# Attention value products taken two units at a time, with a new staging buffer for the transposed probabilities

A Trainium2 kernel in raw Bass, reviewed for correctness before it was run.

## The reference

~~~python
import jax, jax.numpy as jnp
from jax import lax
import numpy as np
D_MODEL = 1024
BATCH = 1
SEQ = 256
DEPTH = 2
GRID_W = 64
CTX_LEN = 256
N_HEADS = 8
N_KV_HEADS = 2
HEAD_DIM = 64
GROUP = N_HEADS // N_KV_HEADS
WINDOW = 128
BLOCK = 128
ROPE_BASE = 10000.0
ROPE_FREQS = HEAD_DIM // 4
CONF_W = 256
CONF_K = 31
SC_W = 256
SC_K = 3
FN_W = 256
FN_GROUPS = 4
FN_GROUP_W = FN_W // FN_GROUPS
N_BRANCH = 4
Q_W = N_HEADS * HEAD_DIM
KV_W = N_KV_HEADS * HEAD_DIM
IN_SIZES = (Q_W, KV_W, KV_W, 2 * CONF_W, SC_W, SC_W, SC_W, FN_W, N_BRANCH * D_MODEL)
IN_W = Q_W + 2 * KV_W + 2 * CONF_W + 3 * SC_W + FN_W + N_BRANCH * D_MODEL
D_FF = 2816
FFN_K = 3
EPS = 1e-6
NEG_INF = -1e30
kernel_name = "hybrid_parallel_mixer_dit_block"
def split_cols(p, sizes):
    idx = []
    acc = 0
    for n in sizes[:-1]:
        acc += n
        idx.append(acc)
    return jnp.split(p, idx, axis=-1)
def rms_norm(x, g):
    xf = x.astype(jnp.float32)
    y = xf * lax.rsqrt(jnp.mean(xf * xf, axis=-1, keepdims=True) + EPS)
    return (y * g.astype(jnp.float32)).astype(x.dtype)
def layer_norm(x, g, b):
    xf = x.astype(jnp.float32)
    mu = jnp.mean(xf, axis=-1, keepdims=True)
    xc = xf - mu
    var = jnp.mean(xc * xc, axis=-1, keepdims=True)
    y = xc * lax.rsqrt(var + EPS) * g.astype(jnp.float32) + b.astype(jnp.float32)
    return y.astype(x.dtype)
def adaln(cvec, w, b):
    m = jax.nn.silu(cvec) @ w + b
    return [t[..., None, :] for t in jnp.split(m, 6, axis=-1)]
def modulate(h, shift, scale):
    return h * (1 + scale) + shift
def dwconv(x, w, b=None):
    k, ch = w.shape
    pad = (k - 1) // 2
    y = lax.conv_general_dilated(
        x, w[:, None, :].astype(x.dtype), window_strides=(1,), padding=[(pad, pad)],
        dimension_numbers=("NWC", "WIO", "NWC"), feature_group_count=ch)
    if b is not None:
        y = y + b.astype(x.dtype)
    return y
def axial_rope_tables(n_tokens):
    rows = n_tokens // GRID_W
    r = jnp.repeat(jnp.arange(rows), GRID_W)
    col = jnp.tile(jnp.arange(GRID_W), rows)
    inv = ROPE_BASE ** (-jnp.arange(ROPE_FREQS, dtype=jnp.float32) / ROPE_FREQS)
    ang = jnp.stack([r, col], axis=-1).astype(jnp.float32)[:, :, None] * inv
    return jnp.cos(ang)[:, None, :, None, :], jnp.sin(ang)[:, None, :, None, :]
def apply_rope(x, cos, sin):
    b, s, h, _ = x.shape
    xs = x.astype(jnp.float32).reshape(b, s, h, 2, 2, ROPE_FREQS)
    rot = jnp.stack([-xs[..., 1, :], xs[..., 0, :]], axis=-2)
    return (xs * cos + rot * sin).reshape(b, s, h, HEAD_DIM).astype(x.dtype)
def attend_with_sink(q, k, v, sink, mask):
    s = jnp.einsum("bqhgd,bkhd->bhgqk", q, k, preferred_element_type=jnp.float32) * (HEAD_DIM ** -0.5)
    if mask is not None:
        s = jnp.where(mask, s, NEG_INF)
    sk = sink.astype(jnp.float32)[None, :, :, None, None]
    m = jnp.maximum(jnp.max(s, axis=-1, keepdims=True), sk)
    p = jnp.exp(s - m)
    denom = jnp.sum(p, axis=-1, keepdims=True) + jnp.exp(sk - m)
    return jnp.einsum("bhgqk,bkhd->bqhgd", (p / denom).astype(v.dtype), v)
def windowed_latent_attention(q, k, v, kc, vc, sink):
    b, s = q.shape[:2]
    nb = s // BLOCK
    band = BLOCK + 2 * WINDOW
    def bands(t):
        tp = jnp.pad(t, ((0, 0), (WINDOW, WINDOW), (0, 0), (0, 0)))
        tb = tp.reshape(b, nb + 2, BLOCK, N_KV_HEADS, HEAD_DIM)
        tb = jnp.concatenate([tb[:, :-2], tb[:, 1:-1], tb[:, 2:]], axis=2)
        return jnp.moveaxis(tb, 1, 0)
    qb = jnp.moveaxis(q.reshape(b, nb, BLOCK, N_KV_HEADS, GROUP, HEAD_DIM), 1, 0)
    rel = jnp.arange(band)[None, :] - WINDOW - jnp.arange(BLOCK)[:, None]
    in_win = jnp.abs(rel) <= WINDOW
    kpos = jnp.arange(nb)[:, None] * BLOCK - WINDOW + jnp.arange(band)[None, :]
    valid = in_win[None] & ((kpos >= 0) & (kpos < s))[:, None, :]
    ctx_ok = jnp.ones((BLOCK, kc.shape[1]), dtype=bool)
    def one_block(args):
        qi, ki, vi, mi = args
        kk = jnp.concatenate([ki, kc], axis=1)
        vv = jnp.concatenate([vi, vc], axis=1)
        mm = jnp.concatenate([mi, ctx_ok], axis=1)
        return attend_with_sink(qi, kk, vv, sink, mm)
    out = lax.map(one_block, (qb, bands(k), bands(v), valid))
    return jnp.moveaxis(out, 0, 1).reshape(b, s, Q_W)
def local_branches(p_conf, p_b, p_c, p_x, p_fn, conf_dw_w, conf_dw_b, conf_ln_g, conf_ln_b, sc_w):
    a, g = jnp.split(p_conf, 2, axis=-1)
    u = dwconv(a * jax.nn.sigmoid(g), conf_dw_w, conf_dw_b)
    y_conf = jax.nn.silu(layer_norm(u, conf_ln_g, conf_ln_b))
    y_sc = p_b * dwconv(p_c * p_x, sc_w)
    bsz, n = p_fn.shape[:2]
    f = p_fn.astype(jnp.float32).reshape(bsz, n, FN_GROUPS, FN_GROUP_W)
    y_fn = jnp.fft.fft2(f, axes=(1, 3), norm="ortho").real.astype(p_fn.dtype).reshape(bsz, n, FN_W)
    return y_conf, y_sc, y_fn
def merge_branches(ys, p_gate, w_brs, w_out):
    gates = jnp.split(jax.nn.sigmoid(p_gate), N_BRANCH, axis=-1)
    m = gates[0] * (ys[0] @ w_brs[0])
    for g, y, w in zip(gates[1:], ys[1:], w_brs[1:]):
        m = m + g * (y @ w)
    return m @ w_out
def mixer_output(p, y_attn, conf_dw_w, conf_dw_b, conf_ln_g, conf_ln_b, sc_w, w_brs, w_out):
    y_conf, y_sc, y_fn = local_branches(p[3], p[4], p[5], p[6], p[7],
                                        conf_dw_w, conf_dw_b, conf_ln_g, conf_ln_b, sc_w)
    return merge_branches((y_attn, y_conf, y_sc, y_fn), p[8], w_brs, w_out)
def conv_ffn(h, w_up, dw_w, dw_b, w_down):
    a, b = jnp.split(h @ w_up, 2, axis=-1)
    return (jax.nn.silu(dwconv(a, dw_w, dw_b)) * b) @ w_down
def setup_inputs(seed: int = 0) -> dict:
    key = jax.random.key(seed)
    ks = jax.random.split(key, 25)
    D = D_MODEL
    def nrm(k, shape, s):
        return jax.random.normal(k, shape, jnp.float32) * s
    return {
        "x": nrm(ks[0], (BATCH, SEQ, D), 1.0),
        "c": nrm(ks[1], (BATCH, D), 1.0),
        "ctx": nrm(ks[2], (BATCH, CTX_LEN, D), 1.0),
        "c_ctx": nrm(ks[3], (D,), 1.0),
        "w_ada": nrm(ks[4], (DEPTH, D, 6 * D), 0.5 * D ** -0.5),
        "b_ada": nrm(ks[5], (DEPTH, 6 * D), 0.02),
        "g_mix": 1.0 + nrm(ks[6], (DEPTH, D), 0.02),
        "w_in": nrm(ks[7], (DEPTH, D, IN_W), D ** -0.5),
        "attn_sink": nrm(ks[8], (DEPTH, N_HEADS), 1.0),
        "conf_dw_w": nrm(ks[9], (DEPTH, CONF_K, CONF_W), CONF_K ** -0.5),
        "conf_dw_b": nrm(ks[10], (DEPTH, CONF_W), 0.02),
        "conf_ln_g": 1.0 + nrm(ks[11], (DEPTH, CONF_W), 0.02),
        "conf_ln_b": nrm(ks[12], (DEPTH, CONF_W), 0.02),
        "sc_w": nrm(ks[13], (DEPTH, SC_K, SC_W), SC_K ** -0.5),
        "w_br_attn": nrm(ks[14], (DEPTH, Q_W, D), Q_W ** -0.5),
        "w_br_conf": nrm(ks[15], (DEPTH, CONF_W, D), CONF_W ** -0.5),
        "w_br_sconv": nrm(ks[16], (DEPTH, SC_W, D), SC_W ** -0.5),
        "w_br_fourier": nrm(ks[17], (DEPTH, FN_W, D), FN_W ** -0.5),
        "w_out": nrm(ks[18], (DEPTH, D, D), D ** -0.5),
        "g_ffn": 1.0 + nrm(ks[19], (DEPTH, D), 0.02),
        "w_up": nrm(ks[20], (DEPTH, D, 2 * D_FF), D ** -0.5),
        "ffn_dw_w": nrm(ks[21], (DEPTH, FFN_K, D_FF), FFN_K ** -0.5),
        "ffn_dw_b": nrm(ks[22], (DEPTH, D_FF), 0.02),
        "w_down": nrm(ks[23], (DEPTH, D_FF, D), D_FF ** -0.5),
        "g_final": 1.0 + nrm(ks[24], (D,), 0.02),
    }
def reference(x, c, ctx, c_ctx, w_ada, b_ada, g_mix, w_in, attn_sink, conf_dw_w, conf_dw_b,
              conf_ln_g, conf_ln_b, sc_w, w_br_attn, w_br_conf, w_br_sconv, w_br_fourier, w_out,
              g_ffn, w_up, ffn_dw_w, ffn_dw_b, w_down, g_final):
    b, s = x.shape[:2]
    lc = ctx.shape[1]
    cos, sin = axial_rope_tables(s)
    for l in range(DEPTH):
        last = l == DEPTH - 1
        sh1, sc1, gt1, sh2, sc2, gt2 = adaln(c, w_ada[l], b_ada[l])
        csh1, csc1, cgt1, csh2, csc2, cgt2 = adaln(c_ctx, w_ada[l], b_ada[l])
        sink = attn_sink[l].reshape(N_KV_HEADS, GROUP)
        w_brs = (w_br_attn[l], w_br_conf[l], w_br_sconv[l], w_br_fourier[l])
        hx = modulate(rms_norm(x, g_mix[l]), sh1, sc1)
        hc = modulate(rms_norm(ctx, g_mix[l]), csh1, csc1)
        px = split_cols(hx @ w_in[l], IN_SIZES)
        q = apply_rope(px[0].reshape(b, s, N_HEADS, HEAD_DIM), cos, sin)
        k = apply_rope(px[1].reshape(b, s, N_KV_HEADS, HEAD_DIM), cos, sin)
        v = px[2].reshape(b, s, N_KV_HEADS, HEAD_DIM)
        if last:
            kc, vc = jnp.split(hc @ w_in[l][:, Q_W:Q_W + 2 * KV_W], 2, axis=-1)
        else:
            pc = split_cols(hc @ w_in[l], IN_SIZES)
            kc, vc = pc[1], pc[2]
        kc = kc.reshape(b, lc, N_KV_HEADS, HEAD_DIM)
        vc = vc.reshape(b, lc, N_KV_HEADS, HEAD_DIM)
        y_attn = windowed_latent_attention(q, k, v, kc, vc, sink)
        x = x + gt1 * mixer_output(px, y_attn, conf_dw_w[l], conf_dw_b[l], conf_ln_g[l],
                                   conf_ln_b[l], sc_w[l], w_brs, w_out[l])
        if not last:
            qc = pc[0].reshape(b, lc, N_KV_HEADS, GROUP, HEAD_DIM)
            yc_attn = attend_with_sink(qc, kc, vc, sink, None).reshape(b, lc, Q_W)
            ctx = ctx + cgt1 * mixer_output(pc, yc_attn, conf_dw_w[l], conf_dw_b[l], conf_ln_g[l],
                                            conf_ln_b[l], sc_w[l], w_brs, w_out[l])
        x = x + gt2 * conv_ffn(modulate(rms_norm(x, g_ffn[l]), sh2, sc2),
                               w_up[l], ffn_dw_w[l], ffn_dw_b[l], w_down[l])
        if not last:
            ctx = ctx + cgt2 * conv_ffn(modulate(rms_norm(ctx, g_ffn[l]), csh2, csc2),
                                        w_up[l], ffn_dw_w[l], ffn_dw_b[l], w_down[l])
    return rms_norm(x, g_final)
_drawn_inputs = setup_inputs
def setup_inputs(seed=0):
    import zlib
    import numpy as np
    out = dict(_drawn_inputs(seed))
    spreads = {}
    factors = {'ctx': 3.307,
     'g_mix': 4.827,
     'attn_sink': 8.0,
     'conf_dw_b': 64.0,
     'conf_ln_g': 200.0,
     'conf_ln_b': 200.0,
     'g_ffn': 20.199,
     'ffn_dw_b': 29.533,
     'g_final': 23.077}
    for name, (base, spread) in spreads.items():
        noise = np.random.default_rng([zlib.crc32(name.encode()), seed]).standard_normal(out[name].shape)
        drawn = base * np.exp(spread * noise) if base else spread * noise
        out[name] = __import__('jax').numpy.asarray(drawn.astype(out[name].dtype))
    for name, factor in factors.items():
        out[name] = (out[name] * factor).astype(out[name].dtype)
    return out
~~~

## The kernel before

This version passed the check below.

Parts that the change does not touch are left out, as marked.

~~~python
from contextlib import ExitStack
import concourse.bass as bass
from concourse import mybir
F32 = mybir.dt.float32
F32R = mybir.dt.float32r
BF16 = mybir.dt.bfloat16
ALU = mybir.AluOpType
ACT = mybir.ActivationFunctionType
AX = mybir.AxisListType
P = 128
D = 1024
DEPTH = 2
SEQ = 256
CTX = 256
KD = D // P
N_HEADS = 8
HEAD = 64
Q_W, KV_W = 512, 128
CONF_W, CONF_K = 256, 31
SC_W, SC_K = 256, 3
FN_W = 256
D_FF = 2816
HALF_FF = D_FF // 2 // P
EPS = 1e-6
NT = SEQ + CTX
PAD = (CONF_K - 1) // 2
SLOTS = 4
AHEAD = 3
TAPS = 2 * CONF_K
POOL_STEPS = 2 * CONF_K
WAVES = 4 * 33
ADA_A, ADA_B = 16, 32
ADA_L = ADA_A + ADA_B
PHASES = [("in", 18, 8), ("fn", 8, 10), ("sc", 8, 10), ("at", 12, 8), ("cf", 8, 10), ("out", 8, 8),
          ("up0", 22, 8), ("dn0", 8, HALF_FF), ("up1", 22, 8), ("dn1", 8, HALF_FF)]
START, SIZE, LEN = {}, [], {}
# ... lines 37 to 40 left out
PER_LAYER = len(SIZE)
DN_LAST = HALF_FF
START_LAST, LEN_LAST = dict(START), dict(LEN)
# ... lines 44 to 47 left out
TOTAL = len(SIZE)
# ... lines 49 to 58 left out
FINISH = 2
ADA_START = {2: START["in"] + 1, 3: START["in"] + 9, 4: START["at"] + 5, 5: START["at"] + 13,
             8: START["up0"] + 2, 9: START["up0"] + 10, 6: START["dn0"],
             7: START["up1"], 10: START["up1"] + 8, 11: START["up1"] + 16}
ORDER = sorted(ADA_START, key=ADA_START.get)
FIRST_SLOTS = 6
FIRST_LEAD = AHEAD + 1
FIRST_LAG = [0, 0, 1, 2]
FIRST_AT = [0, 1, 2, 3]
FIRST_TILES = 2
LAST_LATE, LAST_LAG = ("dn0", "dn1"), 3
POS = {_g: _p for _p, _g in enumerate(ORDER)}
REDUCE = {START["in"] + 16 if _g == 2 else ADA_START[_g] + 10 + (4 <= _g < 8) + (_g == 5): _g for _g in ADA_START}
ADA_END = {ADA_START[_g] + 8: _g for _g in ADA_START}
ADA_AT = {ADA_START[_g] + _k: 8 * _g + _k for _g in ADA_START for _k in range(8)}
assert len(ADA_AT) == DEPTH * ADA_L - ADA_A and max(REDUCE) < PER_LAYER - 1
ROPE_AT = [{5: 0, 6: 1, 7: 2, 8: 3, 15: 4}, {8: 0, 9: 1, 10: 2, 11: 3, 15: 4}]
SWAP_AT = [{8: 0, 9: 1, 10: 2, 11: 3, 18: 4}, {8: 0, 9: 1, 10: 2, 11: 3, 20: 4}]
FILLS = []
# ... lines 78 to 81 left out
PLACE = {_f: _p for _p, _f in enumerate(FILLS)}
# ... lines 83 to 89 left out
AT_ORDER = [(0, 0), (0, 1), (1, 0), (1, 1), (0, 2), (2, 0), (2, 1), (1, 2), (3, 0), (3, 1), (2, 2), (3, 2)]
# ... lines 91 to 97 left out
NVEC = _at
VEC_EARLY = VEC["g_ffn"]
# ... lines 100 to 104 left out
NMAT = _at
SQUARED = {1: 0, 2: 8, 3: 16, 4: 23}
SUMMED = {1: 0, 2: 7, 3: 14, 4: 20}
MEAN_IN, SPREAD_IN = 5, 10
# ... lines 109 to 136 left out
def program(nc, io):
    ctx = ExitStack()
    with ctx:
# ... lines 140 to 150 left out
        SLOT = HALF_FF * P
# ... lines 152 to 156 left out
        X = place("X", [KD, NT])
        h_off = top[0]
        h_hi = place("h_hi", [KD, NT], F32R)
        h_lo = place("h_lo", [KD, NT], F32R)
        y_off = top[0]
        y_hi = place("y_hi", [8, NT], F32R)
        y_lo = place("y_lo", [8, NT], F32R)
        yc_hi = place("yc_hi", [2, NT], F32R)
        yc_lo = place("yc_lo", [2, NT], F32R)
        top[0] = max(top[0], y_off + 4 * (16 * NT + 2 * NT + 2 * 2 * (SEQ + 2)))
        q_off = top[0]
        q = place("q", [4, NT])
# ... lines 169 to 174 left out
        prob2 = place("prob", [2, NT])
        probT = place("probT", [2, NT])
        sqb = place("sqb", [NT])
        sqa_off = top[0]
# ... lines 179 to 185 left out
        nsink = place("nsink", [DEPTH * N_HEADS])
        small = place("small", [2, 6, 2])
        band = at("band", [3, P], BF16, top[0])
        top[0] += 2 * 3 * P
        root_col = place("root_col", [NT // P])
        spare = place("spare", [1])
        q_hi = place("q_hi", [2, P], F32R)
        q_lo = place("q_lo", [2, P], F32R)
        ada_part = place("ada_part", [2, P * KD // 32])
        row_sum = place("row_sum", [4])
        row_root = place("row_root", [2, 2])
        assert top[0] <= nc.sbuf_usable_end, (top[0], nc.sbuf_usable_end)
        gate_rows, g_rows = ada_sum[:, 0, :], ada_sum[:, 1, :]
        mg_hi = at("mg_hi", [KD, NT], F32R, y_off)
        mg_lo = at("mg_lo", [KD, NT], F32R, y_off + 4 * KD * NT)
        assert y_off + 4 * NT * 2 * HALF_FF <= t_off
        hid_hi = at("hid_hi", [HALF_FF, NT], F32R, y_off)
        hid_lo = at("hid_lo", [HALF_FF, NT], F32R, y_off + 4 * HALF_FF * NT)
        k_lo = at("k_lo", [NT], F32R, k_off)
        k_hi = at("k_hi", [NT], F32R, sqa_off)
        x_in = at("x_in", [KD, NT], F32, q_off)
        ada_first = at("ada_first", [FIRST_SLOTS, KD, 2 * P], F32, y_off)
        assert y_off + 4 * FIRST_SLOTS * KD * 2 * P <= q_off + 4 * 5 * NT
        pc = at("pc", [2, NT], F32, y_off + 4 * 16 * NT)
        cx = at("cx", [2, 2, SEQ + 2], F32, y_off + 4 * 18 * NT)
        tmp = [at(f"tmp{b}", [NT], F32, t_off + 4 * NT * b) for b in range(2)]
        sig = [at(f"sig{b}", [NT], F32, t_off + 4 * NT * (2 + b)) for b in range(2)]
        f_upper = [sqa[:, 0:SEQ], sqa[:, SEQ:2 * SEQ]]
        swap = [sig[j // 2][:, SEQ * (j % 2):SEQ * (j % 2 + 1)] for j in range(4)] + [sqa[:, 0:SEQ]]
        qsig = [q[:, b, :] for b in range(2)]
        gtmp = [at(f"gtmp{b}", [NT], F32, sum_off + 4 * NT * b) for b in range(2)]
        gsig = [at(f"gsig{b}", [NT], F32, sum_off + 4 * NT * (2 + b)) for b in range(2)]
        assert 4 * NT * 4 <= 4 * 2 * KD * P
        y_out = at("y_out", [2, D], F32, h_off + 4 * KD * NT)
        psA = [ctx.enter_context(nc.psum_tensor(f"psA{b}", [P, 512], F32)) for b in range(4)]
        psB = [ctx.enter_context(nc.psum_tensor(f"psB{b}", [P, 512], F32)) for b in range(4)]
        def reduce_bank(n):
            if n < START["fn"]:
                return psB[0]
            return psB[n % 2 + (2 if START["cf"] <= n < START["out"] else 0)]
        spread_bank = [psB[3], psB[0]]
        out_bank = psB[2]
        last_bank = [psB[2], psB[1]]
        def gate_bank(layer, n):
            return psA[2 * layer + n % 2]
        def mix_bank(layer, n):
            return psB[1] if layer and n % 2 else psB[3]
        def turn_bank(layer, half):
            return psB[0 if layer else half]
        def score_bank(layer, half):
# ... lines 236 to 238 left out
        def sem(name):
            return ctx.enter_context(nc.semaphore(name))
# ... lines 241 to 265 left out
        s_mm, negm, expd, den, pn, t_mm, pt, o_mm, o_head, o_rest = map(sem, (
            "s_mm", "negm", "expd", "den", "pn", "t_mm", "pt", "o_mm", "o_head", "o_rest"))
        k_head, k_rest, q_head, q_rest = map(sem, ("k_head", "k_rest", "q_head", "q_rest"))
        tap, ln_mean, ln_xc, ln_sq, ln_var, ln_root, ln_inv, ln_n, ln_silu, ln_head, ln_rest = map(sem, (
# ... lines 270 to 303 left out
        def odd_apart(bank):
            return bank[:, 0:SEQ].rearrange("p (odd n) -> p odd n", odd=2)
        def in_turn(y, c, s):
            return y[:, c, s * SEQ:(s + 1) * SEQ].rearrange("p (n odd) -> p odd n", odd=2)
        def batches(layer):
            return [(s, qi, t) for qi in range(2) for t in range(4) for s in range(streams(layer))]
        NB = [len(batches(0)), len(batches(1))]
        B0 = [0, NB[0]]
        def at_place(layer, place, late):
            count, every = NB[layer], 1 + layer
            k, odd = divmod(place - late, every)
            return k if odd == 0 and 0 <= k < count else None
        def halves_at(layer, place, late):
            if layer == 0:
                return [(place - late, half) for half in range(2)] if 0 <= place - late < NB[0] else []
            k, half = divmod(place - late, 2)
            return [(k, half)] if 0 <= k < NB[1] else []
        LATE = [{"turn": 1, "value": 2}, {"turn": 2, "value": 4}]
        PLACES = [18, 19]
        def wide(layer, k):
            return (4 if batches(layer)[k][0] == 0 else 2) * P
        block = ctx.enter_context(nc.Block())
        @block.sync
        def _(sp):
            def slot_free(p, shift=0):
                if p >= SLOTS:
                    item, m = FILLS[p - SLOTS]
                    if item == "w":
                        sp.wait_ge(rest_done, m + 1 + shift)
                    else:
                        sp.wait_ge(ada_acc, ADA_STEPS[m])
            def load_ada(a):
                p = PLACE[("ada", a)]
                slot_free(p)
                sp.dma_start(raw[:, p % SLOTS, 0:KD * P], io["w_ada"][a]).then_inc(raw_full[p % SLOTS], 16)
            for j, (o, n) in enumerate(((0, 2), (2, 2), (4, 2), (6, 1), (7, 1))):
                sp.dma_start(X[:, o:o + n, :], io["x"][:, o:o + n, :]).then_inc(x_full[j], 16)
            sp.dma_start(mat[:, 0:MAT["chan"]], io["mat"][:, 0:MAT["chan"]]).then_inc(mats_in, 16)
            for c in range(KD):
                if c >= FIRST_SLOTS:
                    sp.wait_ge(first_mm, c - FIRST_SLOTS + 1)
                sp.dma_start(ada_first[:, c % FIRST_SLOTS, :, :].rearrange("p k n -> p (k n)"), io["w_first"][c])\
                    .then_inc(first_in[c], 16)
# ... lines 347 to 362 left out
            for layer in range(DEPTH):
                for name, _, tiles in PHASES:
# ... lines 365 to 387 left out
                    if layer == 0 and name == "cf":
                        sp.wait_ge(chunk_done, START["fn"] + 1)
                        sp.wait_ge(tap, CONF_K)
                        sp.wait_ge(tap_pool, POOL_STEPS)
                        sp.wait_ge(o_mm, NB[0])
                        sp.wait_ge(evac, START["at"] + LEN["at"])
                        sp.dma_start(x_in[:, :, :], io["x"]).then_inc(x_again, 16)
# ... lines 395 to 404 left out
        def _(pool):
# ... lines 406 to 408 left out
            pool.tensor_tensor(w_lo[:, 0, FIRST_TILES * P:KD * P], raw[:, 0, FIRST_TILES * P:KD * P],
                               w_hi[:, 0, FIRST_TILES * P:KD * P].bitcast(F32), ALU.subtract).then_inc(first_low, 1)
            pool.wait_ge(first_mm, KD)
            pool.memset(cx[:, :, :, :], 0.0).then_inc(pads, 1)
            for layer in range(DEPTH):
# ... lines 414 to 417 left out
                S = streams(layer)
                T = SEQ * S
# ... lines 420 to 443 left out
                for j in range(CONF_K):
                    w = V("conf_w", TAPS * layer + CONF_K + j)
                    src = glu[:, 1, 0:S, j:j + SEQ]
                    if j == 0:
                        pool.tensor_scalar(dst, src, w, V("conf_b", 2 * layer + 1), ALU.mult, ALU.add)\
                            .then_inc(tap_pool, 2)
                        continue
                    pool.wait_ge(tap_pool, c0 + 2 * j)
                    pool.tensor_scalar(part, src, w, 0.0, ALU.mult, ALU.add).then_inc(tap_pool, 1)
                    pool.wait_ge(tap_pool, c0 + 2 * j + 1)
                    pool.tensor_tensor(dst, dst, part, ALU.add).then_inc(tap_pool, 1)
                def add(n, idx, o, src):
# ... lines 456 to 490 left out
        def _(pe):
# ... lines 492 to 703 left out
            for layer in range(DEPTH):
                n0 = layer * PER_LAYER
                T = SEQ * streams(layer)
# ... lines 707 to 730 left out
                for idx in range(AHEAD if layer else FIRST_LEAD, LEN["in"]):
# ... lines 732 to 744 left out
                    if idx == 15:
# ... lines 746 to 748 left out
                        mm.then_inc(v_mm, 1)
                un, b0 = batches(layer), B0[layer]
                def scores(k):
                    s, qi, t = un[k]
                    k0, nk = (0, 4) if s == 0 else (2, 2)
                    q0 = SEQ * s + P * qi
                    if k == 0:
                        pe.wait_ge(k_rest, layer + 1)
# ... lines 757 to 759 left out
                    else:
                        pe.wait_ge(expd, 3 * (b0 + k - 1) + 2)
                    pe.wait_ge(q_rest, b0 + k + 1)
                    b = (b0 + k) % 2
                    if s == 0:
                        for half in range(2):
                            pe.matmul(score_bank(layer, half)[:, (1 - qi) * P:(2 - qi) * P], band[:, 2, :],
                                      band[:, qi, :], start=True, stop=False, skip_group_check=True)
                    for part, (qs, ks) in enumerate(((q_hi, k_hi), (q_hi, k_lo), (q_lo, k_hi))):
                        for half in range(2):
                            rows = slice(64 * half, 64 * half + 64)
                            mm = pe.matmul(score_bank(layer, half)[:, 0:nk * P], qs[rows, b, :],
                                           ks[rows, k0 * P:(k0 + nk) * P], start=(s == 1 and part == 0),
                                           stop=(part == 2), skip_group_check=(s == 0))
                            if part == 2:
                                mm.then_inc(s_mm, 1)
                def turn(k, half):
                    pe.wait_ge(pn, 2 * (b0 + k) + half + 1)
                    if layer:
                        pe.wait_ge(pt, 2 * (b0 + k) + half)
                    elif k:
                        pe.wait_ge(pt, 2 * (k - 1) + half + 1)
                    for b in range(wide(layer, k) // P):
                        mm = pe.transpose(turn_bank(layer, half)[:, b * P:(b + 1) * P],
                                          prob2[:, half, b * P:(b + 1) * P], M("ident"))
                    mm.then_inc(t_mm, 1)
                def values(k):
                    s, qi, t = un[k]
                    k0, nk = (0, 4) if s == 0 else (2, 2)
                    pe.wait_ge(pt, 2 * (b0 + k) + 2)
                    if b0 + k:
                        pe.wait_ge(o_rest, b0 + k)
                    for b in range(nk):
                        for half in range(2):
                            mm = pe.matmul(out_bank[64 * half:64 * half + 64, 0:P],
                                           v[:, k0 + b, 64 * half:64 * half + 64],
                                           probT[:, half, b * P:(b + 1) * P], start=(b == 0), stop=(b == nk - 1))
                    mm.then_inc(o_mm, 1)
                def attend(place):
                    k = at_place(layer, place, 0)
                    if k is not None:
                        scores(k)
                    k = at_place(layer, place, LATE[layer]["value"])
                    if k is not None:
                        values(k)
                    for k, half in halves_at(layer, place, LATE[layer]["turn"]):
                        turn(k, half)
                def merge(st, hi, lo, tiles, place, mix, wait):
                    pe.wait_ge(rest_done, st.n + 1)
                    reduce_in_front(st)
                    from_h(st, T, gate_bank(layer, st.n)[:, 0:T]).then_inc(gated, 1)
                    reduction_read(st)
                    if place is not None:
                        attend(place)
                    for sem_, count in wait:
                        pe.wait_ge(sem_, count)
                    for c in range(tiles):
                        mm = product(mix[:, 0:T], st, KD + c, hi[:, c, 0:T], lo[:, c, 0:T],
                                     c == 0, c == tiles - 1)
                    mm.then_inc(chunk_done, 1)
                for idx in range(LEN["fn"]):
                    st = Step(n0 + START["fn"] + idx, idx)
                    pe.wait_ge(sigd, 34 * layer + 2 + max(idx - 1, 0))
                    pe.wait_ge(evac, n0 + LEN["in"] - (2 if idx == 0 else 0))
                    merge(st, y_hi[:, 0:2, :], y_lo[:, 0:2, :], 2, idx, mix_bank(layer, st.n),
                          [(fn_rest, fc0 + 2 * streams(layer)), (evac, st.n - layer)])
                for idx in range(LEN["sc"]):
                    st = Step(n0 + START["sc"] + idx, idx)
                    pe.wait_ge(sigd, 34 * layer + 2 + 8 + idx - 1)
                    merge(st, y_hi[:, 2:4, :], y_lo[:, 2:4, :], 2, 8 + idx, mix_bank(layer, st.n),
                          [(sc_rest, 2 * layer + 2), (evac, st.n - layer)])
                m0 = n0 + START["at"]
                for idx in range(LEN["at"]):
# ... lines 833 to 835 left out
                    if part < 2:
                        if group == 0:
                            pe.wait_ge(sigd, 34 * layer + 17 + part)
                        elif group == 1:
                            pe.wait_ge(expd, 3 * (b0 + len(un)))
                        else:
                            pe.wait_ge(sigd, 34 * layer + 18 + 2 * (group - 2) + part + 1)
# ... lines 843 to 850 left out
                    else:
                        if group == 0:
                            pe.wait_ge(o_rest, b0 + len(un))
                            pe.wait_ge(evac, m0)
                        elif group == 1:
# ... lines 856 to 964 left out
        def _(act):
            def head(st, tiles):
# ... lines 967 to 977 left out
                s = (st.n + AHEAD) % SLOTS
                act.activation(w_hi[:, s, 0:tiles * P], raw[:, r, 0:tiles * P], ACT.Copy).then_inc(head_done, 1)
            def size(st, layer, name):
                return SIZE[START[name]] if st.i is not None else SIZE[min(st.n + AHEAD, TOTAL - 1)]
# ... lines 982 to 1051 left out
            for c in range(KD):
                act.wait_ge(first_mm, c + 1)
                if c >= 2:
                    act.wait_ge(first_turn, c - 1)
                act.activation(ada_sum[:, c % 2, 0:2 * P], psB[1][:, 0:2 * P], ACT.Copy).then_inc(first_row, 1)
                if c == 0:
                    act.wait_ge(first_raw, 16)
# ... lines 1059 to 1071 left out
            for layer in range(DEPTH):
                n0 = layer * PER_LAYER
                T = SEQ * streams(layer)
                if layer:
                    norm(layer, 0)
                for idx in range(LEN["in"]):
# ... lines 1078 to 1083 left out
                    if layer == 0 and idx == 8:
                        act.wait_ge(mats_late, 32)
                        act.wait_ge(band_in, 16)
                        act.activation(band[:, 2, :], M("ident"), ACT.Copy).then_inc(band_done, 1)
                        act.activation(band[:, 0:2, :], acc[:, 0, 0:2 * P].rearrange("p (m n) -> p m n", m=2), ACT.Copy)\
                            .then_inc(band_done, 1)
                    if idx == 11:
                        for tb in range(T // P):
                            act.wait_ge(fc_mm, fc0 + tb + 1)
                            act.activation(f_mid(layer, tb), waves(psB[tb]), ACT.Copy).then_inc(fc, 1)
                    if idx == 13:
                        for j in range(2 * streams(layer)):
                            s, c = divmod(j, 2)
                            act.wait_ge(fn_mm, fc0 + j + 1)
                            act.activation(in_turn(y_hi, c, s), odd_apart(psB[j]), ACT.Copy).then_inc(fn_head, 1)
                    if idx in (14, 16):
                        act.wait_ge(chunk_done, st.n + 1)
                        act.activation(sig[(idx - 14) // 2][:, 0:T], psA[st.slot][:, 0:T], ACT.Sigmoid)\
                            .then_inc(sigd, 1)
                early_table(ACT.Exp)
                un, b0 = batches(layer), B0[layer]
                def query_head(k):
                    if k >= len(un):
                        return
                    s, qi, t = un[k]
                    q0 = SEQ * s + P * qi
                    if b0 + k >= 2:
                        act.wait_ge(q_rest, b0 + k - 1)
                        act.wait_ge(s_mm, 2 * (b0 + k) - 2)
                    act.activation(q_hi[:, (b0 + k) % 2, :], q[:, t, q0:q0 + P], ACT.Copy).then_inc(q_head, 1)
                act.wait_ge(rope, 15 * (layer + 1))
                act.activation(k_hi[:, :], k_all[:, :], ACT.Copy).then_inc(k_head, 1)
                for k in range(2):
                    query_head(k)
                act.wait_ge(nsink_done, 1)
                def weigh(k, half):
                    b = b0 + k
                    act.wait_ge(negm, 4 * b + 3)
                    if b:
                        act.wait_ge(t_mm, 2 * (b - 1) + half + 1)
                    act.activation(prob2[:, half, 0:wide(layer, k)], score_bank(layer, half)[:, 0:wide(layer, k)],
                                   ACT.Exp, bias=small[:, b % 2, 1, half:half + 1], scale=HEAD ** -0.5,
                                   accum_out=small[:, b % 2, 2, half:half + 1]).then_inc(expd, 1)
                    if half == 1:
                        act.wait_ge(negm, 4 * b + 4)
                        act.activation(small[:, b % 2, 3, :], small[:, b % 2, 5, :], ACT.Exp).then_inc(expd, 1)
                def share(k):
                    b = b0 + k
                    for half in range(2):
                        act.wait_ge(den, 2 * b + 2)
                        act.activation(prob2[:, half, 0:wide(layer, k)], prob2[:, half, 0:wide(layer, k)], ACT.Copy,
                                       scale=small[:, b % 2, 4, half:half + 1]).then_inc(pn, 1)
                def turned(k, half):
                    b = b0 + k
                    act.wait_ge(t_mm, 2 * b + half + 1)
                    if b:
                        act.wait_ge(o_mm, b)
                    act.activation(probT[:, half, 0:wide(layer, k)], turn_bank(layer, half)[:, 0:wide(layer, k)], ACT.Copy)\
                        .then_inc(pt, 1)
                def attended(k):
                    s, qi, t = un[k]
                    c0 = SEQ * s + P * qi
                    act.wait_ge(o_mm, b0 + k + 1)
                    act.activation(y_hi[:, 4 + t, c0:c0 + P], out_bank[:, 0:P], ACT.Copy)\
                        .then_inc(o_head, 1)
                def attend(place):
                    k = at_place(layer, place, LATE[layer]["value"])
                    if k is not None:
                        attended(k)
                    for k, half in halves_at(layer, place, LATE[layer]["turn"]):
                        turned(k, half)
                    for k, half in halves_at(layer, place, 0):
                        weigh(k, half)
                def attend_late(place):
                    k = at_place(layer, place, LATE[layer]["turn"])
                    if k is not None:
                        share(k)
                def gate(name, b, place=None):
                    def step(st):
                        if place is not None:
                            attend_late(place)
                        head(st, size(st, layer, name))
                        act.wait_ge(gated, 24 * layer + 8 * (b - (b == 3)) + st.idx + 1)
                        act.wait_ge(evac, st.n - (st.idx > 0))
                        if layer == 0 and name == "fn" and st.idx < 2:
                            act.wait_ge(folded, POS[3] + 1)
# ... lines 1170 to 1175 left out
                        if name == "fn" and st.idx in (4, 5):
                            c = st.idx - 4
                            act.wait_ge(sc_step, 12 * layer + 6 * (c + 1))
                            act.activation(y_hi[:, 2 + c, 0:T], pc[:, c, 0:T], ACT.Copy).then_inc(sc_head, 1)
                        if name == "cf" and st.idx > 0:
                            merged_head(st.idx - 1)
                    return step
                def merged_head(o):
                    act.wait_ge(m_sum, 24 * layer + 16 + o + 1)
                    act.activation(mg_hi[:, o, 0:T], branch_sum(layer, o), ACT.Copy, scale=0.5).then_inc(m_head, 1)
                for idx in range(LEN["fn"]):
                    gate("fn", 0, idx)(Step(n0 + START["fn"] + idx, idx))
# ... lines 1188 to 1190 left out
                for idx in range(LEN["at"]):
# ... lines 1192 to 1203 left out
                    if idx == 8:
# ... lines 1205 to 1208 left out
                        for c in range(2):
                            act.wait_ge(ln_silu, 2 * layer + c + 1)
                            act.activation(yc_hi[:, c, 0:T], acc[:, c, 0:T], ACT.Copy).then_inc(ln_head, 1)
                    if part < 2:
                        act.wait_ge(chunk_done, st.n + 1)
# ... lines 1214 to 1238 left out
                for f in range(2):
                    p0 = HALF_FF * (2 * layer + f)
                    past = DN_LAST if layer and f else 0
                    def hidden_head(n, pair, b):
                        act.wait_ge(evac, n)
                        dst = hid_hi[:, bass.ds(pair, 1), 0:T].rearrange("p a t -> p (a t)")
                        act.activation(dst, sig[b][:, 0:T], ACT.Copy).then_inc(hid_head, 1)
                    def lift(st):
                        head(st, size(st, layer, f"up{f}"))
# ... lines 1248 to 1284 left out
        def _(dve):
            def rest(st, tiles):
# ... lines 1287 to 1291 left out
                dve.tensor_tensor(w_lo[:, s, 0:tiles * P], raw[:, r, 0:tiles * P],
                                  w_hi[:, s, 0:tiles * P].bitcast(F32), ALU.subtract).then_inc(rest_done, 1)
            def size(st, name):
                return SIZE[START[name]] if st.i is not None else SIZE[min(st.n + AHEAD, TOTAL - 1)]
# ... lines 1296 to 1418 left out
            def shifted_rest(layer, which, s, kk):
                r, cols = 2 * layer + which, slice(s * SEQ, (s + 1) * SEQ)
                dve.wait_ge(h_head, 16 * r + KD * s + kk + 1)
                dve.scalar_tensor_tensor(h_lo[:, kk, cols], tmp[kk % 2][:, cols], mod[:, layer, 24 * which + kk, s:s + 1],
                                         h_hi[:, kk, cols].bitcast(F32), ALU.add, ALU.subtract).then_inc(h_rest, 1)
            dve.wait_ge(vecs_in, 16)
            first_bias = ada_part[:, 0, 0:KD]
# ... lines 1426 to 1437 left out
            for c in range(KD):
# ... lines 1439 to 1449 left out
                if c == 0:
                    dve.wait_ge(head_done, 1)
                    dve.tensor_tensor(w_lo[:, 0, 0:FIRST_TILES * P], raw[:, 0, 0:FIRST_TILES * P],
                                      w_hi[:, 0, 0:FIRST_TILES * P].bitcast(F32), ALU.subtract).then_inc(rest_done, 1)
                for s in range(2):
                    cols = slice(s * SEQ, (s + 1) * SEQ)
                    dve.wait_ge(h_head, 2 * c + s + 1)
                    dve.scalar_tensor_tensor(h_lo[:, c, cols], tmp[c % 2][:, cols], mod[:, 0, c, s:s + 1],
                                             h_hi[:, c, cols].bitcast(F32), ALU.add, ALU.subtract).then_inc(h_rest, 1)
                if 1 <= c < FIRST_LEAD:
                    rest(Step(c - AHEAD, 0), 8)
            for layer in range(DEPTH):
                n0 = layer * PER_LAYER
                S = streams(layer)
                T = SEQ * S
# ... lines 1465 to 1467 left out
                for idx in range(LEN["in"]):
# ... lines 1469 to 1476 left out
                    if idx == 13:
                        for j in range(2 * S):
                            s, c = divmod(j, 2)
                            dve.wait_ge(fn_head, 4 * layer + j + 1)
                            dve.tensor_tensor(in_turn(y_lo, c, s), odd_apart(psB[j]),
                                              in_turn(y_hi, c, s).bitcast(F32), ALU.subtract).then_inc(fn_rest, 1)
                    if idx not in (14, 16):
                        dve.wait_ge(chunk_done, st.n + 1)
# ... lines 1485 to 1530 left out
                    if layer == 0:
                        ada_behind(st)
                un, b0 = batches(layer), B0[layer]
                def query_rest(k):
                    if k >= len(un):
                        return
                    s, qi, t = un[k]
                    q0 = SEQ * s + P * qi
                    dve.wait_ge(q_head, b0 + k + 1)
                    dve.tensor_tensor(q_lo[:, (b0 + k) % 2, :], q[:, t, q0:q0 + P],
                                      q_hi[:, (b0 + k) % 2, :].bitcast(F32), ALU.subtract).then_inc(q_rest, 1)
                dve.wait_ge(k_head, layer + 1)
                dve.tensor_tensor(k_lo[:, :], k_all[:, :], k_hi[:, :].bitcast(F32), ALU.subtract).then_inc(k_rest, 1)
                for k in range(2):
                    query_rest(k)
# ... lines 1546 to 1555 left out
                def peak(k):
                    _, _, t = un[k]
                    b = b0 + k
                    sm = small[:, b % 2, :, :]
                    sink = nsink[:, layer * N_HEADS + t:layer * N_HEADS + t + 5:4]
                    for half in range(2):
                        dve.wait_ge(s_mm, 2 * b + half + 1)
                        dve.tensor_reduce(sm[:, 0, half:half + 1], score_bank(layer, half)[:, 0:wide(layer, k)], AX.X,
                                          ALU.max).then_inc(negm, 1)
                    dve.wait_ge(negm, 4 * b + 2)
                    dve.scalar_tensor_tensor(sm[:, 1, :], sm[:, 0, :], -HEAD ** -0.5, sink, ALU.mult, ALU.min)\
                        .then_inc(negm, 1)
                    dve.wait_ge(negm, 4 * b + 3)
                    dve.tensor_tensor(sm[:, 5, :], sm[:, 1, :], sink, ALU.subtract).then_inc(negm, 1)
                def weight_sum(k):
                    b = b0 + k
                    sm = small[:, b % 2, :, :]
                    dve.wait_ge(expd, 3 * b + 3)
                    dve.tensor_tensor(sm[:, 4, :], sm[:, 2, :], sm[:, 3, :], ALU.add).then_inc(den, 1)
                    dve.wait_ge(den, 2 * b + 1)
                    dve.reciprocal(sm[:, 4, :], sm[:, 4, :]).then_inc(den, 1)
                def attended_rest(k):
                    s, qi, t = un[k]
                    c0 = SEQ * s + P * qi
                    dve.wait_ge(o_head, b0 + k + 1)
                    dve.tensor_tensor(y_lo[:, 4 + t, c0:c0 + P], out_bank[:, 0:P],
                                      y_hi[:, 4 + t, c0:c0 + P].bitcast(F32), ALU.subtract).then_inc(o_rest, 1)
                def branch(name, b, place=None):
                    def step(st):
                        k = at_place(layer, place, 0) if place is not None else None
                        if k is not None:
                            peak(k)
                        rest(st, size(st, name))
                        if name == "cf" and st.idx > 0:
                            merged_rest(st.idx - 1)
                        o = st.idx
                        if place is not None:
                            if 2 * place < CONF_K:
                                conv_tap(2 * place)
                            k = at_place(layer, place, LATE[layer]["value"])
                            if k is not None:
                                attended_rest(k)
                            if layer and place % 2:
                                weight_sum(place // 2)
                            if 2 * place + 1 < CONF_K:
                                conv_tap(2 * place + 1)
                            if layer == 0:
                                weight_sum(place)
# ... lines 1604 to 1615 left out
                        if name == "fn" and o in (5, 6):
                            c = o - 5
                            dve.wait_ge(sc_head, 2 * layer + c + 1)
                            dve.tensor_tensor(y_lo[:, 2 + c, 0:T], pc[:, c, 0:T],
                                              y_hi[:, 2 + c, 0:T].bitcast(F32), ALU.subtract).then_inc(sc_rest, 1)
                        if place is not None and (layer == 0 or place % 2):
                            query_rest(place // (1 + layer) + 2)
# ... lines 1623 to 1625 left out
                def merged_rest(o):
                    dve.wait_ge(m_head, 8 * layer + o + 1)
                    dve.scalar_tensor_tensor(mg_lo[:, o, 0:T], branch_sum(layer, o), 0.5,
                                             mg_hi[:, o, 0:T].bitcast(F32), ALU.mult, ALU.subtract).then_inc(m_rest, 1)
                for idx in range(LEN["fn"]):
                    branch("fn", 0, idx)(Step(n0 + START["fn"] + idx, idx))
# ... lines 1632 to 1634 left out
                for idx in range(LEN["at"]):
# ... lines 1636 to 1648 left out
                    if idx == 9:
                        for c in range(2):
                            dve.wait_ge(ln_head, 2 * layer + c + 1)
                            dve.tensor_tensor(yc_lo[:, c, 0:T], acc[:, c, 0:T], yc_hi[:, c, 0:T].bitcast(F32),
                                              ALU.subtract).then_inc(ln_rest, 1)
                    if part == 2:
                        for half in range(2):
                            o = 2 * group + half
                            if half == 0:
                                dve.wait_ge(sigd, 34 * layer + 2 + 16 + o + 2)
                                if group == 1:
                                    dve.wait_ge(o_mm, b0 + len(un))
                                dve.wait_ge(chunk_done, st.n + 1)
                                dve.wait_ge(m_sum, 24 * layer + 8 + o)
# ... lines 1663 to 1711 left out
                for f in range(2):
                    p0 = HALF_FF * (2 * layer + f)
                    def lift(st):
# ... lines 1715 to 1720 left out
                        if st.idx % 2 == 0:
                            w = 3 * p0 + 3 * pair
                            c0 = 2 * p0 + 2 * pair
                            t3, p3 = both(tmp[b][:, 0:T], T), both(ps, T)
                            dve.wait_ge(cv, st.up(c0 + 1, 4))
                            dve.scalar_tensor_tensor(t3[:, :, 1:SEQ], p3[:, :, 0:SEQ - 1], Vd("ffn_w", st.up(w, 6)),
                                                     t3[:, :, 1:SEQ], ALU.mult, ALU.add).then_inc(cv, 1)
                            dve.wait_ge(cv, st.up(c0 + 2, 4))
                            dve.scalar_tensor_tensor(t3[:, :, 0:SEQ - 1], p3[:, :, 1:SEQ],
                                                     Vd("ffn_w", st.up(w + 2, 6)), t3[:, :, 0:SEQ - 1],
# ... lines 1731 to 1764 left out
def constants():
# ... lines 1766 to 1771 left out
    put("fold", np.tile(np.eye(32), (4, 1)))
# ... lines 1773 to 1790 left out
    m[:, MAT["cos"]:MAT["cos"] + SEQ] = np.tile(np.cos(a), (2, 1))
    side = np.where(np.arange(P) % 2 == 0, -1.0, 1.0)[:, None].astype(np.float32)
    m[:, MAT["sin"]:MAT["sin"] + SEQ] = np.tile(np.sin(a), (2, 1)) * side
    return m
def kernel(**inputs):
# ... lines 1796 to 1867 left out
    io = {name: nc.dram_tensor(name, x.shape, F32, kind="ExternalInput").ap() for name, x in arrays.items()}
    io["out"] = nc.dram_tensor("out", (SEQ // P, P, D), F32, kind="ExternalOutput").ap()
# ... lines 1870 to 1873 left out
~~~

## The change

The change lets the PE multiply V by the probabilities of two attention units in one pass, so each V block is loaded once per pair and the moving operand is 256 columns wide instead of 128. The transposed probabilities of an even and an odd unit are set side by side in `prob_two`, which reuses space from other buffers: the area at `y_off + 4 * 16 * NT` in layer 0, and the unused second half of the `h_hi` columns in layer 1. The output bank is then evacuated once per pair by ACT (`y_hi`) and DVE (`y_lo`). The semaphores move by two on odd units, so every total stays as it was.

~~~diff
--- before.py
+++ after.py
@@ -203,8 +203,9 @@
         hid_lo = at("hid_lo", [HALF_FF, NT], F32R, y_off + 4 * HALF_FF * NT)
         k_lo = at("k_lo", [NT], F32R, k_off)
         k_hi = at("k_hi", [NT], F32R, sqa_off)
         x_in = at("x_in", [KD, NT], F32, q_off)
+        prob_two = [at("prob_two", [8, 2 * P], F32, y_off + 4 * 16 * NT), at("prob_pair", [KD, NT], F32, h_off)[:, :, SEQ:NT]]
         ada_first = at("ada_first", [FIRST_SLOTS, KD, 2 * P], F32, y_off)
         assert y_off + 4 * FIRST_SLOTS * KD * 2 * P <= q_off + 4 * 5 * NT
         pc = at("pc", [2, NT], F32, y_off + 4 * 16 * NT)
         cx = at("cx", [2, 2, SEQ + 2], F32, y_off + 4 * 18 * NT)
@@ -321,8 +322,13 @@
         LATE = [{"turn": 1, "value": 2}, {"turn": 2, "value": 4}]
         PLACES = [18, 19]
         def wide(layer, k):
             return (4 if batches(layer)[k][0] == 0 else 2) * P
+        def two_units(layer, y, unit):
+            _, qi, t = unit
+            if layer:
+                return y[:, 3 + t:5 + t, P * qi:P * qi + P]
+            return y[:, 4 + t, :].rearrange("p (s n) -> p s n", s=2)[:, :, P * qi:P * qi + P]
         block = ctx.enter_context(nc.Block())
         @block.sync
         def _(sp):
             def slot_free(p, shift=0):
@@ -783,19 +789,21 @@
                         mm = pe.transpose(turn_bank(layer, half)[:, b * P:(b + 1) * P],
                                           prob2[:, half, b * P:(b + 1) * P], M("ident"))
                     mm.then_inc(t_mm, 1)
                 def values(k):
-                    s, qi, t = un[k]
-                    k0, nk = (0, 4) if s == 0 else (2, 2)
+                    if k % 2 == 0:
+                        return
                     pe.wait_ge(pt, 2 * (b0 + k) + 2)
-                    if b0 + k:
-                        pe.wait_ge(o_rest, b0 + k)
-                    for b in range(nk):
+                    if b0 + k > 1:
+                        pe.wait_ge(o_rest, b0 + k - 1)
+                    for b in range(4):
+                        n = P if layer == 0 and b < 2 else 2 * P
                         for half in range(2):
-                            mm = pe.matmul(out_bank[64 * half:64 * half + 64, 0:P],
-                                           v[:, k0 + b, 64 * half:64 * half + 64],
-                                           probT[:, half, b * P:(b + 1) * P], start=(b == 0), stop=(b == nk - 1))
-                    mm.then_inc(o_mm, 1)
+                            mm = pe.matmul(out_bank[64 * half:64 * half + 64, 0:n],
+                                           v[:, b, 64 * half:64 * half + 64],
+                                           prob_two[layer][:, 4 * half + b, 0:n], start=(b == 0), stop=(b == 3),
+                                           skip_group_check=True)
+                    mm.then_inc(o_mm, 2)
                 def attend(place):
                     k = at_place(layer, place, 0)
                     if k is not None:
                         scores(k)
@@ -1135,18 +1143,19 @@
                                        scale=small[:, b % 2, 4, half:half + 1]).then_inc(pn, 1)
                 def turned(k, half):
                     b = b0 + k
                     act.wait_ge(t_mm, 2 * b + half + 1)
-                    if b:
-                        act.wait_ge(o_mm, b)
-                    act.activation(probT[:, half, 0:wide(layer, k)], turn_bank(layer, half)[:, 0:wide(layer, k)], ACT.Copy)\
+                    if b > 1:
+                        act.wait_ge(o_mm, b - k % 2)
+                    n = wide(layer, k) // P
+                    act.activation(prob_two[layer][:, 4 * half + 4 - n:4 * half + 4, k % 2 * P:(k % 2 + 1) * P],
+                                   turn_bank(layer, half)[:, 0:n * P].rearrange("p (b n) -> p b n", b=n), ACT.Copy)\
                         .then_inc(pt, 1)
                 def attended(k):
-                    s, qi, t = un[k]
-                    c0 = SEQ * s + P * qi
-                    act.wait_ge(o_mm, b0 + k + 1)
-                    act.activation(y_hi[:, 4 + t, c0:c0 + P], out_bank[:, 0:P], ACT.Copy)\
-                        .then_inc(o_head, 1)
+                    if k % 2:
+                        act.wait_ge(o_mm, b0 + k + 1)
+                        act.activation(two_units(layer, y_hi, un[k]), out_bank[:, 0:2 * P].rearrange("p (u n) -> p u n", u=2),
+                                       ACT.Copy).then_inc(o_head, 2)
                 def attend(place):
                     k = at_place(layer, place, LATE[layer]["value"])
                     if k is not None:
                         attended(k)
@@ -1574,13 +1583,12 @@
                     dve.tensor_tensor(sm[:, 4, :], sm[:, 2, :], sm[:, 3, :], ALU.add).then_inc(den, 1)
                     dve.wait_ge(den, 2 * b + 1)
                     dve.reciprocal(sm[:, 4, :], sm[:, 4, :]).then_inc(den, 1)
                 def attended_rest(k):
-                    s, qi, t = un[k]
-                    c0 = SEQ * s + P * qi
-                    dve.wait_ge(o_head, b0 + k + 1)
-                    dve.tensor_tensor(y_lo[:, 4 + t, c0:c0 + P], out_bank[:, 0:P],
-                                      y_hi[:, 4 + t, c0:c0 + P].bitcast(F32), ALU.subtract).then_inc(o_rest, 1)
+                    if k % 2:
+                        dve.wait_ge(o_head, b0 + k + 1)
+                        dve.tensor_tensor(two_units(layer, y_lo, un[k]), out_bank[:, 0:2 * P].rearrange("p (u n) -> p u n", u=2),
+                                          two_units(layer, y_hi, un[k]).bitcast(F32), ALU.subtract).then_inc(o_rest, 2)
                 def branch(name, b, place=None):
                     def step(st):
                         k = at_place(layer, place, 0) if place is not None else None
                         if k is not None:
~~~

## The check

The check is the build for the chip, then a run in the instruction-level simulator with its race detector on. The run must end, and the outputs must be finite and agree with the reference within bounds. The ways it can end:

A. it passes
B. a data race: two accesses to the same memory (SBUF, PSUM or DRAM) that nothing orders, a PSUM bank conflict among them
C. a semaphore race: a wait that different increments can meet, or an increment or clear that is not ordered with a wait and can change what the wait sees
D. deadlock or hang: instructions wait on each other for ever, whether the build finds the cycle, the simulator stops, or the run times out
E. NaN or inf turns up in an output or on the way
F. wrong values: finite, but they differ from the reference by more than the check allows
G. a read of memory that was never written or still holds another tile's data, or an access out of bounds
H. the build refuses the kernel: no space, an operand or instruction that the hardware rules do not allow, or a check of the builder such as low-precision accumulation
I. the chip stops the program with an error

## The review, before the run

**Semaphore counts.** `o_mm`, `o_head` and `o_rest` now rise by 2 on odd k. The totals are still 16 in layer 0 and 24 after layer 1, so `wait_ge(o_mm, NB[0])` and `b0 + len(un)` still hold. `values(k)` waits for `o_rest >= b0+k-1`, which means the previous pair has been evacuated. `turned` waits for `o_mm >= b - k % 2`, which means the previous pair has been consumed. Both are right at the first pair of layer 1 (b=16 and b=17 both wait for 16).

**Deadlock.** In layer 0 at place 3, PE runs `scores(3)`, `values(1)`, `turn(2)`, while ACT runs `attended(1)` and then `turned(2)`. `values(1)` needs `pt >= 4`, which ACT gave at place 2. In layer 1 the pair meets at place 6 in the same order. There is no cycle.

**PSUM accumulation.** In layer 0, b=0 starts on columns 0:128 only, and b=2 writes 0:256 without start. The PSUM page of the Trainium skill says a start clears the written bits of the whole bank over the quadrants it touches. Columns 128:256 are therefore overwritten at b=2 and added to at b=3. The two halves lie in different quadrants. Safe.

**Indices.** A context unit fills rows 2 and 3 of each half, matching V blocks 2 and 3, and rows 0 and 1 of its columns are never read. `two_units` gives rows 4+t-1 and 4+t for odd t in layer 1, and both streams of row 4+t in layer 0. Safe.

**`prob_pair` in layer 1.** The context half of `h_hi` is last needed by the K and V products of "in". Those precede the transposes in PE order, and ACT waits on `t_mm`. Later layer-1 products that show their width read columns 0:T with T=256. Safe as far as shown.

**`prob_two` in layer 0: least trusted.** It starts at `y_off + 4 * 16 * NT` and holds 8*256 = 2048 floats. `pc` starts at the same byte and holds 2*512 = 1024 floats, so it is exactly rows 0..3 (half 0). `cx` begins at `18 * NT`, under rows 4..7 (half 1). The space also belongs to `yc_hi`/`yc_lo`, which are not written until the "at" phase, but `pc` is live before that.

- ACT reads `pc[:, c, 0:T]` in "fn" steps 4 and 5, after `act.wait_ge(sc_step, 12 * layer + 6 * (c + 1))`.
- DVE reads it in "fn" steps 5 and 6, after `sc_head`.
- "fn" steps are places 0..7, and with `"turn": 1` ACT writes `prob_two` from place 1 on.

`turned(0)` at place 1 waits only on `t_mm`, and no wait on `sc_step` or `sc_head` stands before it. The producer of `pc` and the reader of `cx` are therefore not visibly ordered against it. By place 4, even units have written columns 0:128 of rows 0..3, and odd units have written 128:256 of rows 2 and 3.

One pair can be worked out entirely from shown code:

- DVE at step 6 runs `weight_sum(6)` and only later reads `pc[:, 1]` (rows 2 and 3).
- That `den` releases `share(6)`, then `turn(6, 0)`, then `turned(6, 0)` at ACT place 7, which writes rows 0..3.
- Nothing in this chain waits for the DVE read. `turned` does not wait on `sc_rest`. The next DVE signal ACT needs is `negm` from `peak(7)`, for `weigh(7)`, which comes after `turned` in `attend`.
- The `evac` and `q_rest` counts ACT and PE need by then come from earlier DVE steps.

The read and the write share bytes and are unordered. Even under lucky timing, `y_hi[:, 2:4]` would receive probabilities in place of the short-convolution result, so the values would be wrong too. The race detector should speak before the comparison.

**Other.** Dtypes stay F32 for the V product, slices stay in range, and both new buffers are aliases, so no space is added.

Chances: A 4%, B 76%, C 1%, D 2%, E 1%, F 13%, G 2%, H 1%, I 0%.

Forecast: B.

## The result

The version failed with a data race.

~~~text
RaceCondition: Single-core race (core 0)
WRITE(prob_two_92) without proper synchronization with prior op WRITE(pc_95) which is Pool instruction #15, but this WRITE is only synchronized with Pool instructions through #9.
Prior Instruction I-1046 :  PL TensorTensor wait:S[sc_step]>=5 out=[dt.float32@pc_95_set:[[1024, 128], [1, 512]]] in=[dt.float32@pc_95_set:[[1024, 128], [1, 512]], dt.float32@X_53_set+3072:[[4096, 128], [1, 512]]] op=AluOpType.mult  update:S[sc_step]++1
Current Instruction I-9215 : ACT Activation wait:S[t_mm]>=1 out=[dt.float32@prob_two_92_set:[[2048, 128], [256, 4], [1, 128]]] in=[dt.float32@psB0_set:[[512, 128], [1, 512]], 0, 1, 0] func=ActivationFunctionType.Copy  update:S[pt]++1
~~~

## The repair

A later version passed the same check. Against the failing version:

~~~diff
--- before.py
+++ after.py
@@ -198,19 +198,21 @@
         gate_rows, g_rows = ada_sum[:, 0, :], ada_sum[:, 1, :]
         mg_hi = at("mg_hi", [KD, NT], F32R, y_off)
         mg_lo = at("mg_lo", [KD, NT], F32R, y_off + 4 * KD * NT)
         assert y_off + 4 * NT * 2 * HALF_FF <= t_off
         hid_hi = at("hid_hi", [HALF_FF, NT], F32R, y_off)
         hid_lo = at("hid_lo", [HALF_FF, NT], F32R, y_off + 4 * HALF_FF * NT)
         k_lo = at("k_lo", [NT], F32R, k_off)
         k_hi = at("k_hi", [NT], F32R, sqa_off)
         x_in = at("x_in", [KD, NT], F32, q_off)
-        prob_two = [at("prob_two", [8, 2 * P], F32, y_off + 4 * 16 * NT), at("prob_pair", [KD, NT], F32, h_off)[:, :, SEQ:NT]]
+        prob_tails = at("prob_tails", [3 * SLOTS, SLOT], F32, base)[:, :, SLOT - P:SLOT]
+        prob_pair = at("prob_pair", [KD, NT], F32, h_off)[:, :, SEQ:NT]
+        assert all(KD * P <= n * P <= SLOT - P for name, n in (("fn", SIZE[START["fn"]]), ("sc", SIZE[START["sc"]]), ("at", SIZE[START["at"]])))
         ada_first = at("ada_first", [FIRST_SLOTS, KD, 2 * P], F32, y_off)
         assert y_off + 4 * FIRST_SLOTS * KD * 2 * P <= q_off + 4 * 5 * NT
         pc = at("pc", [2, NT], F32, y_off + 4 * 16 * NT)
         cx = at("cx", [2, 2, SEQ + 2], F32, y_off + 4 * 18 * NT)
         tmp = [at(f"tmp{b}", [NT], F32, t_off + 4 * NT * b) for b in range(2)]
         sig = [at(f"sig{b}", [NT], F32, t_off + 4 * NT * (2 + b)) for b in range(2)]
         f_upper = [sqa[:, 0:SEQ], sqa[:, SEQ:2 * SEQ]]
         swap = [sig[j // 2][:, SEQ * (j % 2):SEQ * (j % 2 + 1)] for j in range(4)] + [sqa[:, 0:SEQ]]
         qsig = [q[:, b, :] for b in range(2)]
@@ -792,21 +794,27 @@
                 def values(k):
                     if k % 2 == 0:
                         return
                     pe.wait_ge(pt, 2 * (b0 + k) + 2)
                     if b0 + k > 1:
                         pe.wait_ge(o_rest, b0 + k - 1)
                     for b in range(4):
                         n = P if layer == 0 and b < 2 else 2 * P
                         for half in range(2):
+                            if layer:
+                                prob = prob_pair[:, 4 * half + b, :]
+                            elif b < 2:
+                                prob = prob_tails[:, 6 * half + b, :]
+                            else:
+                                prob = prob_tails[:, 6 * half + b:6 * half + b + 3:2, :]
                             mm = pe.matmul(out_bank[64 * half:64 * half + 64, 0:n],
                                            v[:, b, 64 * half:64 * half + 64],
-                                           prob_two[layer][:, 4 * half + b, 0:n], start=(b == 0), stop=(b == 3),
+                                           prob, start=(b == 0), stop=(b == 3),
                                            skip_group_check=True)
                     mm.then_inc(o_mm, 2)
                 def attend(place):
                     k = at_place(layer, place, 0)
                     if k is not None:
                         scores(k)
                     k = at_place(layer, place, LATE[layer]["value"])
                     if k is not None:
                         values(k)
@@ -1141,19 +1149,23 @@
                         act.wait_ge(den, 2 * b + 2)
                         act.activation(prob2[:, half, 0:wide(layer, k)], prob2[:, half, 0:wide(layer, k)], ACT.Copy,
                                        scale=small[:, b % 2, 4, half:half + 1]).then_inc(pn, 1)
                 def turned(k, half):
                     b = b0 + k
                     act.wait_ge(t_mm, 2 * b + half + 1)
                     if b > 1:
                         act.wait_ge(o_mm, b - k % 2)
                     n = wide(layer, k) // P
-                    act.activation(prob_two[layer][:, 4 * half + 4 - n:4 * half + 4, k % 2 * P:(k % 2 + 1) * P],
+                    if layer:
+                        into = prob_pair[:, 4 * half:4 * half + 4, k % 2 * P:(k % 2 + 1) * P]
+                    else:
+                        into = prob_tails[:, 6 * half + 4 * (k % 2):6 * half + 4 * (k % 2) + n, :]
+                    act.activation(into,
                                    turn_bank(layer, half)[:, 0:n * P].rearrange("p (b n) -> p b n", b=n), ACT.Copy)\
                         .then_inc(pt, 1)
                 def attended(k):
                     if k % 2:
                         act.wait_ge(o_mm, b0 + k + 1)
                         act.activation(two_units(layer, y_hi, un[k]), out_bank[:, 0:2 * P].rearrange("p (u n) -> p u n", u=2),
                                        ACT.Copy).then_inc(o_head, 2)
                 def attend(place):
                     k = at_place(layer, place, LATE[layer]["value"])
~~~

## Why

**The fault** is the address given to the new buffer for layer 0:

`prob_two = [at("prob_two", [8, 2 * P], F32, y_off + 4 * 16 * NT), ...`

Three lines further down stands `pc = at("pc", [2, NT], F32, y_off + 4 * 16 * NT)`, the same byte. `NT` is 512, so `pc` holds 1024 floats per partition. `prob_two` holds 8 * 256 = 2048 floats, so its rows 0 to 3 lie on `pc` and rows 4 to 7 lie on `cx`, which starts at `18 * NT`. The buffers are live together: `pc` receives the short convolution from Pool, and ACT copies it to `y_hi` in "fn" steps 4 and 5.

**The message.**
- The ACT instruction waits for `t_mm>=1`. In `turned` the wait is `2 * b + half + 1`, so b = 0 and half = 0: the first transposed unit of layer 0.
- `halves_at` with `"turn": 1` gives k = 0 at place 1, which is "fn" step 1. The output `[256, 4], [1, 128]` is rows 0 to 3, columns 0:128.
- In `pc` these rows cover floats 0..127 and 256..383 of `pc[:, 0]`, and the same ranges of `pc[:, 1]`.
- The Pool instruction writes all 512 floats of `pc[:, 0]`. It waits for `sc_step>=5` and adds one, which brings the count to the 6 that ACT's step 4 demands (`12 * layer + 6 * (c + 1)`, layer 0, c = 0).
- That wait stands three steps after the write. Before the write, ACT is ordered only after Pool instructions through #9, and this one is #15.

The dependency chain of the write (scores, softmax, transpose) does not pass through Pool's short convolution, so nothing in it supplies the missing order.

A wait on `sc_step` in front of `turned` would order ACT's write after Pool's, but it would still come before ACT's own copy of `pc`. ACT would then overwrite finished parts of `pc[:, 0]` before step 4 copies them, and the short-convolution branch would receive probabilities (not run). The repair therefore changes the place.

**The repair.** `prob_tails` replaces the layer-0 buffer, and no probability is written to `pc` or `cx` any more. It takes the last 128 columns of twelve weight slots. `SLOT` is 11 * 128 = 1408, so the tail starts at 1280. "fn" and "sc" use 10 tiles, which is 1280 columns, and "at" uses 8. The new `assert` states this for those three phases, and with `LATE[0]` the last value product of layer 0 falls at place 17, in "at". This is a cure: the two buffers no longer share bytes.

The indexing in `values` and `turned` follows from the new layout. Tails are separate rows, so the even unit fills rows `6 * half` to `6 * half + 3` and the odd unit fills the next two. The stepped slice `6 * half + b:6 * half + b + 3:2` joins the two units for b = 2 and 3. The layer-1 branches keep `prob_pair` and its indices, so they have no part in the cure. The paired counts of `o_mm`, `o_head` and `o_rest`, the accumulation that starts on 128 columns and goes on with 256, and `two_units` are untouched, and that version passed.

**Not settled.** The report names one pair. Whether the writes over `cx` and DVE's reads of `pc` would also have been reported is not shown. That `base` begins the three weight buffers rests on lines left out.

## On a chip

Yes: the engines run independent streams, and the overview page of the Trainium skill calls unsynchronised access to the same memory a real hazard. If Pool's write falls between ACT's write and the value product, that product reads Pool's numbers as probabilities; if ACT writes after Pool and before step 4, the short-convolution branch receives probabilities. This rests on that page and on the addresses in the code; no chip run is shown.

## The review in hindsight

The review was right in both place and letter. The deciding step was to turn both addresses into rows: `pc` is "exactly rows 0..3 (half 0)". It then set the first write, "`turned(0)` at place 1 waits only on `t_mm`", against the later `sc_step` wait. That is the reported pair: Pool's write of `pc` and the first transposed copy.

It also saw that lucky timing would not help, because `pc` is read after the write. That explains why the repair moves the buffer instead of adding a wait.

One step claims too much. The second pair, DVE's read at step 6 against `turned(6, 0)`, is said to be "worked out entirely from shown code". The place where ACT's `gate` calls `attend`, the waits in ACT's `head`, and the DVE lines just before the `pc` read are all left out. That pair is plausible, but the tool did not report it; the simpler first pair was enough.

## What to carry to other kernels

When a change lays a new buffer over an old one by byte offset, list every other alias of that range and compare the first new write with the last old write and the last old read, by engine and step. A wait that stands later in the writer's own program does not order the write. If the old contents are still to be read afterwards, a wait on the old write alone is not enough: the new write must also come after that read, or the buffer needs another place. When a buffer borrows the unused end of another, assert the sizes that leave it unused, as the repair does.
